# A change to a kernel

A Trainium2 kernel in raw Bass. Each change is traced through the code before it is run; then its result is given, and at the end why.

## The inputs

From the reference program:

~~~python
D_MODEL = 1024
BATCH = 1
SEQ = 1024
DEPTH = 1
DEC_BATCH = 8
DEC_SEQ = 1
PAST_LEN = 4096
PAGE_SIZE = 128
N_META = 16
SSD_HEADS = 8
SSD_HEAD_DIM = 64
SSD_WIDTH = SSD_HEADS * SSD_HEAD_DIM
SSD_GROUPS = 2
D_STATE = 64
CONV_W = 4
CONV_DIM = SSD_WIDTH + 2 * SSD_GROUPS * D_STATE
SSD_CHUNK = 128
MLA_HEADS = 8
QK_NOPE = 64
QK_ROPE = 32
QK_DIM = QK_NOPE + QK_ROPE
V_DIM = 64
MLA_WIDTH = MLA_HEADS * V_DIM
Q_LORA = 384
KV_LORA = 256
ROPE_THETA = 10000.0
Q_BLOCK = 128
ATTN_SCALE = QK_DIM ** -0.5
D_FF = -(-8 * D_MODEL // (3 * 256)) * 256
EPS = 1e-6
IN_COLS = SSD_WIDTH + CONV_DIM + SSD_HEADS + Q_LORA + KV_LORA + QK_ROPE
IN_SPLITS = (SSD_WIDTH, SSD_WIDTH + CONV_DIM, SSD_WIDTH + CONV_DIM + SSD_HEADS,
             SSD_WIDTH + CONV_DIM + SSD_HEADS + Q_LORA, IN_COLS - QK_ROPE)
kernel_name = 'hybrid_ssd_mla_meta_decoder_step'
~~~

The reference program's inputs, by name, type and shape:

~~~text
x_prompt: float32 [1, 1024, 1024]
x_sample: float32 [8, 1, 1024]
cache_kv_latent: float32 [1, 320, 128, 256]
cache_k_rope: float32 [1, 320, 128, 32]
state_conv: float32 [1, 8, 3, 768]
state_ssm: float32 [1, 8, 8, 64, 64]
page_table: int32 [8, 32]
meta_tokens: float32 [16, 1024]
attn_norm_g: float32 [1, 1024]
w_in: float32 [1, 1024, 1960]
conv_w: float32 [1, 4, 768]
conv_b: float32 [1, 768]
dt_bias: float32 [1, 8]
a_log: float32 [1, 8]
d_skip: float32 [1, 8]
ssd_norm_g: float32 [1, 512]
q_norm_g: float32 [1, 384]
w_uq: float32 [1, 384, 768]
kv_norm_g: float32 [1, 256]
w_ukv: float32 [1, 256, 1024]
q_head_g_nope: float32 [1, 64]
q_head_g_rope: float32 [1, 16]
k_head_g_nope: float32 [1, 64]
k_head_g_rope: float32 [1, 16]
mla_out_g: float32 [1, 512]
w_out: float32 [1, 1024, 1024]
ffn_norm_g: float32 [1, 1024]
w_gate: float32 [1, 1024, 2816]
w_up: float32 [1, 1024, 2816]
w_down: float32 [1, 2816, 1024]
~~~

## The kernel

This version passes the check below. Parts that the changes do not touch are left out, as marked.

~~~python
import math
from contextlib import ExitStack
import concourse.bass as bass
from concourse import mybir
F32 = mybir.dt.float32
F32R = mybir.dt.float32r
I32 = mybir.dt.int32
ALU = mybir.AluOpType
ACT = mybir.ActivationFunctionType
AXX = mybir.AxisListType.X
RMAX = bass.bass_isa.ReduceOp.max
ds = bass.ds
P = 128
# ... lines 14 to 23 left out
SW = SH * SP_
CONV = SW + 2 * SG * SN
CT = CONV // P
H, NOPE, ROPE, VD = 8, 64, 32, 64
HALF = ROPE // 2
QK = NOPE + ROPE
QL, KL = 384, 256
# ... lines 31 to 37 left out
SCALE = QK ** -0.5
NEG = -1e30
KM = (SW + H * VD) // P
# ... lines 41 to 66 left out
    shape.insert(axis, n)
    return ap.unsqueeze(axis).to_broadcast(shape)
# ... lines 69 to 74 stand in the diff
    def sem(name):
        sems.append(nc.alloc_semaphore("t_" + name))
        return sems[-1]
    ps = ctx.enter_context(nc.psum_tensor("t_ps", [P, 8, 512], F32))
    w_in = regions.wide.views()("t_w_in", [P, KD, IN])
    stout, rawl = sb("stout", [P, 2, P]), sb("rawl", [3, CONV])
    ys, lat, kr, v = sb("ys", [P, SW]), sb("lat", [P, KL]), sb("kr", [P, ROPE]), sb("v", [P, SW])
    qT, kT = sb("qT", [QK, H, P]), sb("kT", [QK, H, P])
    assert nc.sbuf_base <= regions.wide.base + 4 * (2 * H * T + KD * (SEQ + NS))
    w_uq = sb("w_uq", [P, QL // P, H * QK])
    w_ukv = sb("w_ukv", [P, KL // P, H * (NOPE + VD)])
# ... lines 86 to 91 left out
    gqk = sb("gqk", [QK, 1])
    gk = sb("gk", [QK, 1])
# ... lines 94 to 115 left out
    conv = sb("conv", [P, CT, P])
    ex = sb("ex", [P, CT, P])
# ... lines 118 to 132 left out
    clT = sb("clT", [P, 5, P])
    q = sb("q", [P, H, QK])
    qsq = sb("qsq", [P, H, QK])
    k = sb("k", [P, H, QK])
    ksq = sb("ksq", [P, H, NOPE])
    rp = sb("rp", [P, 4, H, HALF])
# ... lines 139 to 148 left out
    xbc_ready0 xbc_ready1 xbc_copied0 xbc_copied1 z_ready z_copied dq_ready dq_copied kv_ready kv_copied
    halo_done conv_done conv_exp conv_silu z_exp z_silu dt_in dt_exp dt_w dt_ln dt_done ud_ready
    cl_squared cl_rstd cl_normed clT_ready0 clT_ready1 clT_copied0 clT_copied1
    xs_ready bT_ready xs_copied bn_copied acs_ready acs_copied bc_ready bc_taken cb_ready cb_taken
    seg_done seg_exp last_exp decay_in decay_exp cz_ready att_ready xdt_ready xw_ready dx_ready
    yd_ready yo_ready st_ready yd_taken yo_taken st_taken state_done
    q_ready kvu_ready q_copied kn_squared v_copied kn_taken kr_done kr_squared q_roped q_squared qk_sums qk_rstd
    q_normed k_normed qT_ready0 qT_ready1 kT_ready0 kT_ready1 qT_copied0 qT_copied1 kT_copied0 kT_copied1
    y_done y_squared y_rstd y_normed
    sconv_ready sconv_copied rawn_ready rawn_copied rawl_ready rawl_copied stout_ready stout_copied""".split()
    S = {n: sem(n) for n in names}
# ... lines 160 to 166 left out
    def out(ins, name):
        ins.then_inc(S[name], 1)
    def rows(t):
        return ODD if isinstance(t, int) and t == 0 else P
    def after(eng, name, n):
        if not (isinstance(n, int) and n <= 0):
            eng.wait_ge(S[name], n)
# ... lines 174 to 178 left out
    def _(sp):
# ... lines 180 to 191 left out
        def store(t):
# ... lines 193 to 198 left out
            for lo, hi, at, prompt in pieces:
                dst = a["kv_latent_prompt"][0, 0, ds(at, hi - lo), :] if prompt else a["kv_latent_sample"][0, :, 0, :]
                sp.dma_start(dst, lat[lo:hi, :]).then_inc(stored["lat"], 16)
# ... lines 202 to 234 left out
        for dst, name in ((gqk, "q"), (gk, "k")):
            load_small(dst[0:NOPE, :], a[name + "_head_g_nope"].rearrange("o d -> d o"))
            for j in range(2):
                load_small(dst[NOPE + j * HALF:NOPE + (j + 1) * HALF, :], a[name + "_head_g_rope"].rearrange("o d -> d o"))
        sp.dma_start(w_uq[:, :, :], a["w_uq"][0].rearrange("(k p) n -> p k n", p=P)).then_inc(up_weights, 16)
# ... lines 240 to 281 left out
    def _(pool):
# ... lines 283 to 285 left out
        def norm_x(t):
            R = rows(t)
            after(pool, "x_squared", t + 1)
# ... lines 289 to 306 left out
        def rope(dst, src, tmp, t, R, heads):
            c, sn = cs_now[0:R, 0:HALF], cs_now[0:R, HALF:2 * HALF]
            if heads:
                c, sn = bc(c, H, 1), bc(sn, H, 1)
                x1, x2, d1, d2 = src[:, :, 0:HALF], src[:, :, HALF:ROPE], dst[:, :, 0:HALF], dst[:, :, HALF:ROPE]
            else:
                x1, x2, d1, d2 = src[:, 0:HALF], src[:, HALF:ROPE], dst[:, 0:HALF], dst[:, HALF:ROPE]
            pool.tensor_tensor(out=tmp[0], in0=x1, in1=c, op=ALU.mult)
            pool.tensor_tensor(out=tmp[1], in0=x2, in1=sn, op=ALU.mult)
            pool.tensor_tensor(out=tmp[2], in0=x1, in1=sn, op=ALU.mult)
# ... lines 317 to 323 stand in the diff
            out(rstd(stc[0:R, 2:4], stc[0:R, 0:2]), "cl_rstd")
            pool.wait_ge(S["conv_silu"], t + 1)
            out(pool.tensor_tensor(out=cz[:, :, 0:R], in0=bc(conv[:, CT - 1, 0:R], SG, 1), in1=gmask[:, :, 0:R],
                                   op=ALU.mult), "cz_ready")
            pool_steps(pool, pool.tensor_copy(cs_now[:, :], cs[:, ds(t, 1), :].rearrange("p o d -> p (o d)")))
            free(pool, "kr", t)
            pool.wait_ge(S["kv_copied"], t + 1)
            out(rope(kr[0:R, :], kv[p][0:R, KL:N_KV], [krt[0:R, j, :] for j in range(4)], t, R, False), "kr_done")
            pool.wait_ge(S["dt_done"], t + 1)
            out(pool.tensor_tensor(out=ud[0:C, :, 0:C], in0=bc(upper[0:C, 0:C], SH, 1),
                                   in1=bc(dts[0:C, DTA, :], C, 2), op=ALU.mult), "ud_ready")
# ... lines 335 to 340 stand in the diff
                                   in1=bc(dts[0:C, DEC, :], SP_, 2), op=ALU.mult), "xw_ready")
            pool.wait_ge(S["seg_exp"], t + 1)
            pool.wait_ge(S["cb_taken"], t + 1)
            for g in range(SG):
                ins = pool.tensor_tensor(out=seg[0:C, 4 * g:4 * g + 4, 0:C], in0=seg[0:C, 4 * g:4 * g + 4, 0:C],
                                         in1=bc(cbm[0:C, g, 0:C], 4, 1), op=ALU.mult)
# ... lines 347 to 354 stand in the diff
                                                in1=stq[0:R, 4 * H:4 * H + 1].to_broadcast([R, H]), op=ALU.add))
            out(rstd(stq[0:R, 2 * H:4 * H], stq[0:R, 0:2 * H]), "qk_rstd")
            pool.wait_ge(S["qk_rstd"], t + 1)
            out(pool.tensor_tensor(out=q[0:R, :, :], in0=q[0:R, :, :], in1=bc(stq[0:R, 2 * H:3 * H], QK, 2),
                                   op=ALU.mult), "q_normed")
            out(pool.tensor_tensor(out=k[0:R, :, NOPE:QK], in0=bc(kr[0:R, :], H, 1),
# ... lines 361 to 374 stand in the diff
        act.dma_start(attn_g[:, :], a["attn_norm_g"].rearrange("o (k p) -> p (o k)", p=P)).then_inc(gain_loaded, 16)
        def copy(dst, src, name):
            out(act.activation(dst, src, ACT.Copy), name)
        def square_x(t, c, p):
            R = rows(t)
# ... lines 380 to 383 left out
            after(act, "x_normed", t)
            out(act.activation(junk[0:R, :], x[p][0:R, :], ACT.Square, scale=D ** -0.5,
                               accum_out=stx[0:R, 0:1]), "x_squared")
        def copy_xT(t):
            R = rows(t)
            after(act, "kv_ready", t)
            for j in range(2):
                act.wait_ge(S[f"xT_ready{j}"], t + 1)
                copy(xT[:, 4 * j:4 * j + 4, 0:R], ps[:, j, 0:4 * R].rearrange("p (k r) -> p k r", r=R), f"xT_copied{j}")
        def copy_xbc(t, p):
            R = rows(t)
            after(act, "halo_done", t)
            act.wait_ge(S["xbc_ready0"], t + 1)
            copy(raw[p][:, 0:4, 3:3 + R], ps[:, 2, 0:4 * R].rearrange("p (k r) -> p k r", r=R), "xbc_copied0")
            act.wait_ge(S["xbc_ready1"], t + 1)
            copy(raw[p][:, 4:6, 3:3 + R], ps[:, 3, 0:2 * R].rearrange("p (k r) -> p k r", r=R), "xbc_copied1")
            act.wait_ge(S["z_ready"], t + 1)
            after(act, "y_done", t - 1)
            copy(z[p][0:R, :], ps[0:R, 0, :], "z_copied")
        def copy_rest(t, p):
            R = rows(t)
            act.wait_ge(S["dq_ready"], t + 1)
            copy(dq[p][0:R, :], ps[0:R, 1, 0:N_DQ], "dq_copied")
            act.wait_ge(S["kv_ready"], t + 1)
            copy(kv[p][0:R, :], ps[0:R, 2, 0:N_KV], "kv_copied")
        def exp_conv(t):
            R = rows(t)
            act.wait_ge(S["conv_done"], t + 1)
            out(act.activation(ex[:, :, 0:R], conv[:, :, 0:R], ACT.Exp, scale=-1.0), "conv_exp")
# ... lines 413 to 419 left out
        copy(rawn[:, 4 * P:], ps[32:32 + ODD, 5, 0:2 * P], "rawn_copied")
        act.wait_ge(S["z_ready"], 1)
        copy(z[0][0:ODD, :], ps[64:64 + ODD, 0, :], "z_copied")
        act.wait_ge(S["dq_ready"], 1)
        copy(dq[0][0:ODD, :], ps[96:96 + ODD, 1, 0:N_DQ], "dq_copied")
        act.wait_ge(S["kv_ready"], 1)
        copy(kv[0][0:ODD, :], ps[32:32 + ODD, 2, 0:N_KV], "kv_copied")
        act.wait_ge(S["sconv_ready"], 1)
        copy(sT[:, :, :], ps[:, 3, 0:CT * N_TAPS].rearrange("p (c r) -> p c r", c=CT), "sconv_copied")
        act.wait_ge(S["xbc_ready0"], 1)
        copy(raw[0][:, 0:4, 3:3 + ODD], ps[:, 6, 0:4 * ODD].rearrange("p (k r) -> p k r", r=ODD), "xbc_copied0")
# ... lines 431 to 436 stand in the diff
            act.wait_ge(S["dt_in"], t + 1)
# ... lines 438 to 445 left out
            if after_it:
# ... lines 447 to 456 stand in the diff
            act.activation(dts[0:C, EACS, :], ps[0:C, 7, 0:SH], ACT.Exp)
            copy(dts[0:C, ACS, :], ps[0:C, 7, 0:SH], "acs_copied")
            act.wait_ge(S["bc_ready"], t + 1)
            last = ps[:, 6:8, 0:4 * C].rearrange("p b (h i) -> p b h i", i=C)[:, :, :, C - 1]
            out(act.activation(dts[:, DLAST, :].rearrange("p (b h) -> p b h", b=2), last, ACT.Exp), "last_exp")
            act.wait_ge(S["decay_in"], t + 1)
            out(act.activation(dts[0:C, DEC, :], dts[0:C, DIN, :], ACT.Exp), "decay_exp")
            act.wait_ge(S["seg_done"], t + 1)
            out(act.activation(seg[0:C, :, 0:C], seg[0:C, :, 0:C], ACT.Exp), "seg_exp")
            if ahead:
                square_x(t + 2, c + 1, p)
# ... lines 468 to 477 stand in the diff
            copy(v[0:R, :].rearrange("p (b h d) -> p b h d", b=2, d=VD), up[:, :, :, NOPE:NOPE + VD], "v_copied")
            act.wait_ge(S["kr_done"], t + 1)
            out(act.activation(junk_kr[0:R, :], kr[0:R, :], ACT.Square, scale=QK ** -0.5,
                               accum_out=stq[0:R, 4 * H:4 * H + 1]), "kr_squared")
            act.wait_ge(S["q_roped"], t + 1)
            out(act.activation(qsq[0:R, :, :], q[0:R, :, :], ACT.Square, scale=QK ** -0.5), "q_squared")
            if ahead:
# ... lines 485 to 492 left out
            for j, b in ((0, 5), (1, 4)):
                act.wait_ge(S[f"kT_ready{j}"], t + 1)
                copy(kT[:, 4 * j:4 * j + 4, 0:R], ps[0:QK, b, 0:4 * R].rearrange("p (h r) -> p h r", r=R), f"kT_copied{j}")
        exp_conv(0)
        iteration(0, 0, 0, True, True)
        act.wait_ge(stored["odd"], 16 * N_ODD_STORES)
        with act.Fori(0, 3) as i:
            act_steps.begin(i, ACT_TWO)
            iteration(i * 2 + 1, i, 1, True, True)
            iteration(i * 2 + 2, i + 1, 0, True, True)
            act_steps.end(3)
        iteration(7, 3, 1, False, True)
        iteration(8, 4, 0, False, False)
        act.wait_ge(S["rawl_ready"], 1)
        act.activation(rawl[:, 0:4 * P], ps[0:3, 6, :], ACT.Copy)
        copy(rawl[:, 4 * P:], ps[0:3, 7, 0:2 * P], "rawl_copied")
        act.wait_ge(S["stout_ready"], 1)
        copy(stout[:, :, :], ps[:, 5, 0:2 * P].rearrange("p (b n) -> p b n", b=2), "stout_copied")
    @block.vector
    def _(dve):
        def add_one_reciprocal(ap):
            dve_steps(dve, dve.tensor_scalar(ap, ap, 1.0, None, ALU.add))
            dve_steps(dve, dve.reciprocal(ap, ap))
        def norm_x(t, p):
            R = rows(t)
# ... lines 518 to 529 left out
        def convolve(t, p):
            R = rows(t)
# ... lines 532 to 536 left out
            dve.wait_ge(S["xbc_copied1"], t + 1)
            for kk in range(4):
                for j in range(CT):
# ... lines 540 to 543 left out
                    for lo, hi, src in parts:
                        o = conv[:, j, lo:hi]
# ... lines 546 to 550 left out
                if kk < 3:
                    dve_steps(dve, ins)
# ... lines 553 to 558 stand in the diff
            C = META if odd else P
            dve.wait_ge(S["dq_copied"], t + 1)
            out(dve.tensor_tensor(out=dts[0:R, V, :], in0=dq[p][0:R, 0:SH], in1=dt_b[0:R, :], op=ALU.add), "dt_in")
            dve.wait_ge(S["dt_exp"], t + 1)
# ... lines 563 to 576 stand in the diff
            dve_steps(dve, dve.tensor_scalar(dts[0:R, V, :], dts[0:R, V, :], 0.0, None, ALU.max))
            dve_steps(dve, dve.tensor_tensor(out=dts[0:R, DT, :], in0=dts[0:R, V, :], in1=dts[0:R, LN, :], op=ALU.add))
# ... lines 579 to 583 left out
            dve.wait_ge(S["last_exp"], t + 1)
# ... lines 585 to 590 left out
            out(ins, "seg_done")
            dve.wait_ge(S["cb_ready"], t + 1)
            out(dve.tensor_tensor(out=cbm[0:C, :, 0:C], in0=ps[0:C, 5, 2 * P:2 * P + 2 * C].rearrange("p (g i) -> p g i", g=SG),
                                  in1=bc(upper[0:C, 0:C], SG, 1), op=ALU.mult), "cb_taken")
            dve.wait_ge(S["z_exp"], t + 1)
            add_one_reciprocal(zex[0:R, :])
            out(dve.tensor_tensor(out=z[p][0:R, :], in0=z[p][0:R, :], in1=zex[0:R, :], op=ALU.mult), "z_silu")
            if ahead:
                norm_x(t + 2, p)
            if after_it:
# ... lines 601 to 613 left out
            dve_steps(dve, dve.tensor_tensor(out=y[0:C, :], in0=y[0:C, :], in1=dx[0:C, :], op=ALU.add))
            out(dve.tensor_tensor(out=y[0:C, :], in0=y[0:C, :], in1=z[p][0:C, :], op=ALU.mult), "y_done")
# ... lines 616 to 622 stand in the diff
            dve.wait_ge(S["last_exp"], t + 1)
            half = [slice(0, SN), slice(SN, P)]
# ... lines 625 to 633 left out
            for j, b in ((0, 7), (1, 6)):
                dve.wait_ge(S[f"qT_ready{j}"], t + 1)
                out(dve.tensor_scalar(qT[:, 4 * j:4 * j + 4, 0:R], ps[0:QK, b, 0:4 * R].rearrange("p (h r) -> p h r", r=R),
# ... lines 637 to 647 left out
        for kd in range(QL // P):
            ins = dve.tensor_scalar(w_uq[:, kd, :], w_uq[:, kd, :], qn_g[:, kd:kd + 1], None, ALU.mult)
        out(ins, "up_folded")
        dve_steps(dve, dve.tensor_tensor(out=gqk[:, :], in0=gqk[:, :], in1=gk[:, :], op=ALU.mult))
        iteration(0, 0, True, True)
        dve.wait_ge(stored["odd"], 16 * N_ODD_STORES)
        with dve.Fori(0, 3) as i:
            dve_steps.begin(i, DVE_TWO)
            iteration(i * 2 + 1, 1, True, True)
            iteration(i * 2 + 2, 0, True, True)
            dve_steps.end(3)
        iteration(7, 1, False, True)
        iteration(8, 0, False, False)
    @block.tensor
    def _(pe):
        def product(dst, lhsT, rhs, name):
            for n, (l, r) in enumerate(zip(lhsT, rhs)):
                ins = pe.matmul(dst, l, r, start=(n == 0), stop=(n == len(lhsT) - 1))
            if name:
                out(ins, name)
        def turn(dst, srcs, name):
            for d, src in zip(dst, srcs):
                ins = pe.transpose(d, src, ident[0:src.shape[0], 0:src.shape[0]])
            out(ins, name)
        def turn_x(t, p):
            R = rows(t)
            pe.wait_ge(S["x_normed"], t + 1)
            for j, before in ((0, "z_copied"), (1, "dq_copied")):
                after(pe, before, t)
                turn([ps[:, j, n * R:(n + 1) * R] for n in range(4)],
                     [x[p][0:R, kd * P:(kd + 1) * P] for kd in range(4 * j, 4 * j + 4)], f"xT_ready{j}")
        def project_xbc(t, j, cts, before):
            R = rows(t)
            pe.wait_ge(S["xT_copied0"], t + 1)
            pe.wait_ge(S["xT_copied1"], t + 1)
            after(pe, before, t)
            for n, ct in enumerate(cts):
                product(ps[:, 2 + j, n * R:(n + 1) * R],
                        [w_in[:, kd, C_XBC + ct * P:C_XBC + (ct + 1) * P] for kd in range(KD)],
                        [xT[:, kd, 0:R] for kd in range(KD)], f"xbc_ready{j}" if ct == cts[-1] else None)
        def project_x(t):
            project_xbc(t, 0, range(0, 4), "kv_copied")
        def project_bcz(t):
            R = rows(t)
            project_xbc(t, 1, range(4, 6), "xbc_copied1")
            product(ps[0:R, 0, :], [xT[:, kd, 0:R] for kd in range(KD)], [w_in[:, kd, 0:SW] for kd in range(KD)], "z_ready")
        def project_rest(t):
            R = rows(t)
            for b, lo, n, name in ((1, C_DT, N_DQ, "dq_ready"), (2, C_KV, N_KV, "kv_ready")):
                if b == 2:
# ... lines 698 to 703 stand in the diff
            if after_it:
                project_bcz(t + 1)
            pe.wait_ge(S["cl_normed"], t + 1)
# ... lines 707 to 718 stand in the diff
            product(ps[0:C, 7, 0:SH], [upper[0:C, 0:C]], [dts[0:C, DTA, :]], "acs_ready")
            pe.wait_ge(S["ud_ready"], t + 1)
# ... lines 721 to 723 left out
            for b in range(2):
                product(ps[:, 6 + b, 0:4 * C], [ones[0:C, :]], [ud[0:C, 4 * b:4 * b + 4, 0:C]], "bc_ready" if b else None)
            pe.wait_ge(S["cz_ready"], t + 1)
            pe.wait_ge(S["bn_copied"], t + 1)
            product(ps[0:C, 5, 2 * P:2 * P + 2 * C], [conv[:, 4, 0:C]], [cz[:, :, 0:C]], "cb_ready")
            if after_it:
# ... lines 730 to 746 stand in the diff
            pe.wait_ge(S["att_ready"], t + 1)
            pe.wait_ge(S["q_copied"], t + 1)
            for h in range(SH):
# ... lines 750 to 755 stand in the diff
                project_x(t + 2)
            pe.wait_ge(S["xw_ready"], t + 1)
            pe.wait_ge(S["yd_taken"], t + 1)
            product(ps[:, 4, :], [bn[0:C, 0:P]], [xw[0:C, :]], "st_ready")
# ... lines 760 to 765 stand in the diff
            pe.wait_ge(S["k_normed"], t + 1)
            for j, b, before in ((0, 5, "yo_taken"), (1, 4, "state_done")):
                pe.wait_ge(S[before], t + 1)
                turn([ps[0:QK, b, n * R:(n + 1) * R] for n in range(4)],
# ... lines 770 to 783 left out
        turn([ps[:, 3, n * N_TAPS:(n + 1) * N_TAPS] for n in range(CT)],
             [sconv[:, n * P:(n + 1) * P] for n in range(CT)], "sconv_ready")
        pe.wait_ge(S["rawn_copied"], 1)
        turn([ps[:, 6, n * ODD:(n + 1) * ODD] for n in range(4)], [rawn[:, n * P:(n + 1) * P] for n in range(4)], "xbc_ready0")
        turn([ps[:, 7, n * ODD:(n + 1) * ODD] for n in range(2)], [rawn[:, n * P:(n + 1) * P] for n in range(4, CT)],
             "xbc_ready1")
        pe.wait_ge(S["xbc_copied1"], 1)
# ... lines 791 to 793 left out
        iteration(0, 0, True, True)
        with pe.Fori(0, 3) as i:
            iteration(i * 2 + 1, 1, True, True)
            iteration(i * 2 + 2, 0, True, True)
        iteration(7, 1, False, True)
        iteration(8, 0, False, False)
        pe.wait_ge(S["qT_copied1"], NT + 1)
        turn([ps[0:3, 6 + n // 4, n % 4 * P:(n % 4 + 1) * P] for n in range(CT)],
             [raw[0][:, n, P:P + 3] for n in range(CT)], "rawl_ready")
        pe.wait_ge(S["kT_copied0"], NT + 1)
        turn([ps[:, 5, n * P:(n + 1) * P] for n in range(2)], [state[:, n * P:(n + 1) * P] for n in range(2)], "stout_ready")
# ... lines 805 to 809 left out
class Regions:
# ... lines 811 to 817 left out
    def add(self, nc, ctx):
        self.n_hi = self.arena(ctx, "n_hi", KD * (SEQ + NS))
        self.w_hi = self.arena(ctx, "w_hi", KM * D)
        self.rows = self.arena(ctx, "rows", 2 * KD * P)
# ... lines 822 to 836 left out
class QkvLoads:
    EARLY = 4
    def __init__(self, nc, ctx, s, regions):
        self.s = s
        self.q, self.k = regions.n_lo.views()("a_q", [QK, H, T]), regions.w_lo.views()("a_k", [QK, H, T])
        size = 4 * (NT + 1) * H * VD
        self.v = nc.alloc_sbuf_tensor_at("a_v", [P, NT + 1, H * VD], F32, offset=nc.sbuf_top // 32 * 32 - size)
        sem = lambda name: ctx.enter_context(nc.semaphore(name))
        self.loaded = [sem(f"a_loaded{t}") for t in range(5)]
        self.stored = {n: sem("t_stored_" + n) for n in "ys lat kr qT kT v".split()}
# ... lines 847 to 858 left out
class OutWeights:
    def __init__(self, nc, ctx, regions):
# ... lines 861 to 863 left out
        rows = regions.rows.views()
        self.ys = [rows(f"m_ys{i}", [P, SW]) for i in range(2)]
        self.at = [rows(f"m_at{i}", [P, H * VD]) for i in range(2)]
# ... lines 867 to 871 left out
        R, row, att_row = (NS, T, SEQ) if t == 0 else (P, (t - 1) * P + META, (t - 1) * P)
# ... lines 873 to 883 left out
class Pages:
    def __init__(self, nc, ctx, a, s, regions):
# ... lines 886 to 891 left out
        self.wk = sb("wk", [P, 2, H * NOPE])
        self.ident = sb("ident", [P, P])
        self.qn = sb("qn", [NOPE, H, NS])
# ... lines 895 to 897 left out
    def load_ids_and_weights(self, sp):
        sp.dma_start(self.ids[:, :], self.a["page_table"].rearrange("b n -> (b n)").unsqueeze(0)).then_inc(self.ids_loaded, 16)
        ukv = self.a["w_ukv"][0].rearrange("(c p) (h x) -> p c h x", p=P, x=NOPE + VD)
        for c in range(2):
            sp.dma_start(by_head(self.wk[:, c, :], NOPE), ukv[:, c, :, 0:NOPE]).then_inc(self.w_loaded, 16)
        sp.dma_start(self.qn[:, :, :], self.s["qT"][:, 0:NOPE, T:TOK].rearrange("h d b -> d h b")).then_inc(self.w_loaded, 16)
        for j in range(GP):
            sp.dma_start(self.qr[j * ROPE:(j + 1) * ROPE, :, :],
                         self.s["qT"][:, NOPE:QK, T:TOK].rearrange("h d b -> d h b")).then_inc(self.w_loaded, 16)
# ... lines 907 to 916 left out
def attention_block(nc, s, pages, regions, qkv):
# ... lines 918 to 944 left out
    ps = ctx.enter_context(nc.psum_tensor("a_ps", [P, 8, 512], F32))
# ... lines 946 to 949 left out
    at_rows = regions.rows.views()
# ... lines 951 to 956 left out
    att = sb("att", [P, NT, H * VD])
    atail = sb("atail", [P, H // HT, VD])
# ... lines 959 to 997 left out
    def _(sp):
# ... lines 999 to 1007 left out
        for name in ("lat", "kr"):
            sp.wait_ge(qkv.stored[name], 16 * (NT + 2))
        pages.load(sp, 1, 1)
        def store_heads(t, h0, h1):
            lo = META if t == 0 else 0
            cols = slice(h0 * VD, h1 * VD)
            sp.dma_start(s["att"][t * P + lo - META:(t + 1) * P - META, cols], att[lo:P, t, cols]).then_inc(att_stored, 16)
        def store_tail(u):
            sp.wait_ge(att_done, outputs(tails[u]))
            for j in range(HT):
                h = u * HT + j
                sp.dma_start(s["att"][SEQ - META:SEQ, h * VD:(h + 1) * VD],
# ... lines 1020 to 1047 left out
    def _(dve):
# ... lines 1049 to 1075 left out
        def finish(j):
# ... lines 1077 to 1080 left out
            cols = slice(heads[0] * VD, (heads[-1] + 1) * VD)
            dve.tensor_tensor(out=by_head(att[:, t, cols], VD), in0=by_head(ps[:, BACK_BANK, 0:len(heads) * VD], VD),
                              in1=bc(l, VD, 2), op=ALU.mult).then_inc(att_done, 1)
        def finish_tail(n):
# ... lines 1085 to 1088 left out
            dve.tensor_scalar(atail[:, u, :], ps[:, O_BANK, 0:VD], l, None, ALU.mult).then_inc(att_done, 1)
# ... lines 1090 to 1135 left out
    def _(pe):
# ... lines 1137 to 1162 left out
        def turn(n):
            pe.wait_ge(exp_done, n + 1)
            for g in range(2):
                if n >= 1:
                    pe.wait_ge(copied[g], first_turns(n) - 1 if g == 0 else n)
                if not is_tail(n):
                    t = units[n][0]
                    cols = [(i * (t + 1) + b) * P for i, h, b in blocks_of(n)[g]]
                else:
                    cols = [(g * 4 + b) * P for b in range(4)]
                for c, lo in enumerate(cols):
                    ins = pe.transpose(ps[:, 6 + g, c * P:(c + 1) * P], prob[n % 2][:, lo:lo + P], ident[:, :])
                ins.then_inc(turned[g], 1)
        def values(j):
# ... lines 1177 to 1181 left out
            for w in range(len(heads_of(j)) // 2):
# ... lines 1183 to 1190 left out
                for b in range(t + 1):
                    for i, h in enumerate(pair):
                        n, g, c = blocks[h][b]
                        pe.wait_ge(copied[g], first_turns(n) if g == 0 else n + 1)
                        for lo in range(0, VD, QT):
                            ins = pe.matmul(ps[i * VD + lo:i * VD + lo + QT, O_BANK, w * P:(w + 1) * P],
                                            v[:, qkv.slot(b), h * VD + lo:h * VD + lo + QT], pt[g][pt_slot(n)][:, c, :],
# ... lines 1198 to 1206 left out
        def tail_values(n):
            u = tails.index(n)
            pe.wait_ge(oT_copied, sum(job[-1] < n for job in jobs))
            def weigh(b, w, src):
                for i in range(HT):
                    h = u * HT + i
                    ins = pe.matmul(ps[i * QT:(i + 1) * QT, O_BANK, 0:VD], src[0:w, i * QT:(i + 1) * QT],
                                    v[0:w, qkv.slot(b), h * VD:(h + 1) * VD], start=(b == 0), stop=(b == NT))
# ... lines 1215 to 1225 left out
        for n in range(K + BACK):
            if 2 <= n < K + 2:
                turn(n - 2)
# ... lines 1229 to 1238 left out
class Decode:
    def __init__(self, nc, ctx, a, s, pages, regions):
# ... lines 1241 to 1253 left out
        self.wv = tail("s_b_wv", [P, 2, H * VD])
        self.q1, self.k1 = tail("s_b_q1", [NS, H, QK]), tail("s_b_k1", [NS, H, QK])
        self.gq, self.gk = tail("s_b_gq", [NS, QK]), tail("s_b_gk", [NS, QK])
        self.v1, self.oup = tail("s_b_v1", [NS, H * VD]), tail("s_b_oup", [NS, H * VD])
# ... lines 1258 to 1266 left out
        self.S = {n: sem(n) for n in names}
        self.pool_steps, self.dve_steps = Steps(sem("pool_steps"), "samples pool"), Steps(sem("dve_steps"), "samples dve")
    def out(self, ins, name):
        ins.then_inc(self.S[name], 1)
# ... lines 1271 to 1274 left out
    def load_new(self, sp):
        a, s = self.a, self.s
        ukv = a["w_ukv"][0].rearrange("(c p) (h x) -> p c h x", p=P, x=NOPE + VD)
        for c in range(2):
            sp.dma_start(self.wv[:, c, :].rearrange("p (h x) -> p h x", x=VD), ukv[:, c, :, NOPE:]).then_inc(self.new_loaded, 16)
# ... lines 1280 to 1282 left out
        for dst, n in ((self.gq, "q"), (self.gk, "k")):
            sp.dma_start(dst[:, 0:NOPE], a[n + "_head_g_nope"].to_broadcast([NS, NOPE])).then_inc(self.new_loaded, 16)
            for j in range(2):
                sp.dma_start(dst[:, NOPE + j * HALF:NOPE + (j + 1) * HALF],
# ... lines 1287 to 1319 left out
        S, ps, ssq, sraw, rs, steps = self.S, self.ps, self.ssq[p], self.sraw[p], self.rs, self.dve_steps
# ... lines 1321 to 1359 left out
    def merge(self, dve):
        S, steps, row = self.S, self.dve_steps, lambda i: self.mg[:, i, :]
# ... lines 1362 to 1371 left out
        dve.tensor_tensor(out=by_head(self.v1[:, :], VD), in0=by_head(self.v1[:, :], VD), in1=bc(row(self.ER), VD, 2), op=ALU.mult)
        dve.wait_ge(S["up_ready"], 1)
        steps(dve, dve.tensor_tensor(out=by_head(self.oup[:, :], VD), in0=by_head(self.ps[0:NS, 7, :], VD),
                                     in1=bc(row(self.AR), VD, 2), op=ALU.mult))
# ... lines 1376 to 1402 left out
    def up(self, pe):
        pe.wait_ge(self.new_loaded, 16 * self.N_NEW)
        pe.wait_ge(self.S["oT_copied"], NS + 1)
        for h in range(H):
            for c in range(2):
                ins = pe.matmul(self.ps[0:NS, 7, h * VD:(h + 1) * VD], self.oLT[:, c, h, :], self.wv[:, c, h * VD:(h + 1) * VD],
                                start=(c == 0), stop=(c == 1))
        self.out(ins, "up_ready")
def samples_block(nc, a, s, pages, regions, weights, d):
# ... lines 1412 to 1416 left out
    ps = d.ps
# ... lines 1418 to 1423 left out
    wk_hi = sb("wk_hi", [P, 2, H * NOPE], F32R)
    wk_lo = sb("wk_lo", [P, 2, H * NOPE], F32R)
    wkT = regions.rows.views()("s_b_wkT", [NOPE, H, 2, P])
    qabs = sb("qabs", [P, 2 + GP, NS, HP])
    qab = [sb(f"qab{i}", [P, 2 + GP, HP]) for i in range(2)]
    ksq = [sb(f"ksq{i}", [P, H * NOPE]) for i in range(2)]
# ... lines 1430 to 1442 left out
    S, pool_steps, dve_steps = d.S, d.pool_steps, d.dve_steps
# ... lines 1444 to 1446 left out
    def after(eng, name, n):
        if not (isinstance(n, int) and n <= 0):
            eng.wait_ge(S[name], n)
    @block.sync
    def _(sp):
        ukv = a["w_ukv"][0].rearrange("(c p) (h x) -> p c h x", p=P, x=NOPE + VD)
# ... lines 1453 to 1489 left out
    def _(act):
        act.wait_ge(w_loaded, 16 * N_W)
        out(act.activation(wk_hi[:, :, :], wk[:, :, :], ACT.Copy), "wk_hi_done")
        for j in (0, 2):
            act.wait_ge(S["wkT_ready"], j + 1)
            out(act.activation(wkT[:, 2 * j:2 * j + 2, :, :].rearrange("p h c l -> p (h c l)"), ps[0:NOPE, 4 + j, :], ACT.Copy), "wkT_copied")
        HIGH_AFTER = {(6, 1): 2, (7, 1): 5}
        def high_parts(b, g):
            gg = d.group_of(b, g)
            after(act, "sum_done", gg - 1)
# ... lines 1500 to 1503 left out
        def slot(b, p, g, ahead, behind):
            gg = d.group_of(b, g)
            if ahead:
# ... lines 1507 to 1509 left out
            for j in range(GP):
# ... lines 1511 to 1514 left out
                out(act.activation(ksq[j % 2][:, :], ps[:, 3 + j % 2, :], ACT.Square, scale=QK ** -0.5), "sq_done")
# ... lines 1516 to 1553 left out
    def _(pool):
        def rope_squares(b, p):
            for g in range(NG):
                pool.wait_ge(lat_loaded[p][g], (b - p + 2) * (GP * 16))
            after(pool, "krs_done", b)
# ... lines 1559 to 1566 left out
        def slot(b, p, g, ahead, behind):
            if ahead:
# ... lines 1569 to 1624 left out
    def _(dve):
# ... lines 1626 to 1635 left out
        def take_query(b, p):
            after(dve, "sc_ready", (b - 1) * NG)
            out(dve.tensor_scalar(qab[p][:, :, :], qabs[:, :, ds(b, 1), :].rearrange("p c o h -> p c (o h)"),
                                  1.0, None, ALU.mult), "qab_ready")
        def rope_sums(b):
            dve.wait_ge(S["krsq_done"], b + 1)
            dve_steps(dve, dve.tensor_reduce(d.krs[:, :], krsq[:, :, :], AXX, ALU.add))
            out(dve.tensor_scalar(d.krs[:, :], d.krs[:, :], 1.0 / QK, EPS, ALU.mult, ALU.add), "krs_done")
        def slot(b, p, g, ahead, behind):
            gg = d.group_of(b, g)
            if ahead:
# ... lines 1647 to 1650 left out
            for j in range(GP):
                dve.wait_ge(S["sq_done"], gg * GP + j + 1)
                out(dve.tensor_reduce(ssq[p][:, GP * g + j, :], by_head(ksq[j % 2][:, :], NOPE), AXX, ALU.add), "red_done")
# ... lines 1654 to 1663 left out
        for j in (1, 3):
            dve.wait_ge(S["wkT_ready"], j + 1)
            out(dve.tensor_copy(wkT[:, 2 * j:2 * j + 2, :, :].rearrange("p h c l -> p (h c l)"), ps[0:NOPE, 4 + j, :]), "wkT_copied")
# ... lines 1667 to 1707 left out
    def _(pe):
        pe.wait_ge(w_loaded, 16 * N_W)
        for j in range(4):
            for n in range(4):
                h, c = 2 * j + n // 2, n % 2
                ins = pe.transpose(ps[0:NOPE, 4 + j, n * P:(n + 1) * P], wk[:, c, h * NOPE:(h + 1) * NOPE], pages.ident[:, :])
            out(ins, "wkT_ready")
        def turn(b, p, g):
            gg = d.group_of(b, g)
            pe.wait_ge(lat_loaded[p][g], (b - p + 2) * (GP * 16))
            page = lambda j, lo, hi: latn[p][:, GP * g + j, lo:hi]
            for bank in range(2):
                after(pe, "l_done", 2 * gg + bank - 1)
                for c in range(2):
                    for j in range(2):
                        at = (c * 2 + j) * P
                        ins = pe.transpose(ps[:, bank, at:at + P], page(2 * bank + j, c * P, (c + 1) * P), pages.ident[:, :])
                out(ins, "t_ready")
            after(pe, "tc_copied", gg)
            out(pe.transpose(ps[:, 2, 0:P], krn[p][:, GP * g:GP * (g + 1), :].rearrange("p j d -> p (j d)"), pages.ident[:, :]), "tc_ready")
        def slot(b, p, g, ahead, behind):
            gg = d.group_of(b, g)
            if ahead:
                nb, ng = following(b, g)
                turn(nb, p if ng else 1 - p, ng)
# ... lines 1733 to 1750 left out
            after(pe, "sc_copied", gg)
# ... lines 1752 to 1768 left out
        turn(0, 0, 0)
# ... lines 1770 to 1787 left out
class UpWeights:
    def __init__(self, nc, ctx, regions):
# ... lines 1790 to 1792 left out
        self.raw = regions.rows.views()("gu_raw", [P, 2, KD, P])
# ... lines 1794 to 1807 left out
def mixing_block(nc, a, s, h, nT_hi, nT_lo, up, regions, weights, d):
# ... lines 1809 to 1811 left out
    ps = d.ps
    AW = H * VD
# ... lines 1814 to 1818 left out
    at_halves = up.halves.views()
# ... lines 1820 to 1828 left out
    S = {x: sem(x) for x in names}
    pool_steps, dve_steps = Steps(sem("pool_steps"), "mixing pool"), Steps(sem("dve_steps"), "mixing dve")
    block = ctx.enter_context(nc.Block())
    def out(ins, name):
        ins.then_inc(S[name], 1)
    def after(eng, name, count):
        if count > 0:
            eng.wait_ge(S[name], count)
    def tile(i):
        return i + 1 if i < LAST else 0
    def rows(i):
        return NS if i == LAST else P
# ... lines 1841 to 1843 left out
    def _(sp):
# ... lines 1845 to 1857 left out
        up.load(sp, a, 0)
    @block.gpsimd
    def _(pool):
# ... lines 1861 to 1863 left out
        def att_rstd(i):
            pool.wait_ge(S["at_squared"], i + 1)
            out(rstd(st_at[i % 2], rows(i)), "at_rstd")
        def low_parts(i):
            R = rows(i)
# ... lines 1869 to 1877 left out
        for i in range(NT + 1):
# ... lines 1879 to 1882 left out
            if i < LAST:
                pool.wait_ge(S["h_squared"], i + 1)
                out(rstd(st[i % 2], rows(i)), "h_rstd")
        up.low(pool, 0, 0, 0)
    @block.scalar
    def _(act):
# ... lines 1889 to 1906 left out
        for i in range(NT + 1):
# ... lines 1908 to 1918 left out
            if i == LAST:
                act.wait_ge(up.loaded, 32)
# ... lines 1921 to 2069 left out
def ffn_block(nc, a, ps, h, nT_hi, nT_lo, up, regions):
# ... lines 2071 to 2097 left out
    S = {x: sem(x) for x in names}
    dve_steps, pool_steps = Steps(sem("dve_steps"), "ffn dve"), Steps(sem("pool_steps"), "ffn pool")
    block = ctx.enter_context(nc.Block())
    def out(ins, name):
        ins.then_inc(S[name], 1)
# ... lines 2103 to 2114 left out
    def _(sp):
        def load_up(f):
            col = f * P if known(f) else sp.snap(f * P)
            sp.wait_ge(up.lo_done, f * 2)
# ... lines 2119 to 2258 left out
    def _(pe):
        def hidden(f, fi):
            for c in range(NC):
# ... lines 2262 to 2272 left out
                for j, name in enumerate(("gate_ready", "up_ready")):
                    if c == 0:
                        pe.wait_ge(up.lo_done, f * 2 + j + 1)
# ... lines 2276 to 2315 left out
def program(nc, a):
# ... lines 2317 to 2322 left out
    with nc.allow_non_contiguous_dma(reason="small vectors into columns"):
        with ExitStack() as kept, ExitStack() as both:
# ... lines 2325 to 2336 left out
            up = UpWeights(nc, kept, regions)
# ... lines 2338 to 2373 left out
~~~

## The check

Each version is built for the chip and then run in the instruction-level simulator with its race detector on. The run must end, and the outputs must be finite and agree with the reference within bounds. A version can fail by a data race, a semaphore race, a deadlock, NaN or inf, wrong values, a read of memory that it has not written, or a refusal by the build. The simulator fills memory that was never written with NaN and refuses most reads of bytes that still belong to an earlier tile.

## Change 1, to the kernel above

~~~diff
--- before.py
+++ after.py
@@ -69,6 +69,7 @@
 def by_head(ap, width):
     return ap.rearrange("p (h d) -> p h d", d=width)
 def tiles_block(nc, a, s, regions, loads):
+    Q_BANK, U_BANK = {True: 4, False: 0}, {True: 6, False: 2}
     ctx = ExitStack()
     sb = lambda name, shape: ctx.enter_context(nc.sbuf_tensor("t_" + name, shape, F32))
     sems = []
@@ -317,7 +318,11 @@
             pool_steps(pool, pool.tensor_tensor(out=tmp[3], in0=x2, in1=c, op=ALU.mult))
             pool.tensor_tensor(out=d1, in0=tmp[0], in1=tmp[1], op=ALU.subtract)
             return pool.tensor_tensor(out=d2, in0=tmp[2], in1=tmp[3], op=ALU.add)
-        def iteration(t, p, ahead):
+        def rope_q(t):
+            R = rows(t)
+            pool.wait_ge(S["q_copied"], t + 1)
+            out(rope(q[0:R, :, NOPE:QK], q[0:R, :, NOPE:QK], [rp[0:R, j, :, :] for j in range(4)], t, R, True), "q_roped")
+        def iteration(t, p, ahead, after_it):
             R = rows(t)
             C = META if R == ODD else P
             pool.wait_ge(S["cl_squared"], t + 1)
@@ -335,6 +340,8 @@
             pool.wait_ge(S["xs_copied"], t + 1)
             out(pool.tensor_tensor(out=by_head(dx[0:C, :], SP_), in0=by_head(xs[0:C, :], SP_),
                                    in1=bc(d_skip[0:C, :], SP_, 2), op=ALU.mult), "dx_ready")
+            if not after_it:
+                rope_q(t)
             pool.wait_ge(S["decay_exp"], t + 1)
             pool.wait_ge(S["xdt_ready"], t + 1)
             out(pool.tensor_tensor(out=by_head(xw[0:C, :], SP_), in0=by_head(xdt[0:C, :], SP_),
@@ -347,8 +354,8 @@
             out(ins, "att_ready")
             if ahead:
                 norm_x(t + 2)
-            pool.wait_ge(S["q_copied"], t + 1)
-            out(rope(q[0:R, :, NOPE:QK], q[0:R, :, NOPE:QK], [rp[0:R, j, :, :] for j in range(4)], t, R, True), "q_roped")
+            if after_it:
+                rope_q(t)
             pool.wait_ge(S["qk_sums"], t + 1)
             pool.wait_ge(S["kr_squared"], t + 1)
             pool_steps(pool, pool.tensor_tensor(out=stq[0:R, H:2 * H], in0=stq[0:R, H:2 * H],
@@ -361,14 +368,14 @@
                                    in1=bc(stq[0:R, 3 * H:4 * H], ROPE, 2), op=ALU.mult), "k_normed")
             pool.wait_ge(S["y_squared"], t + 1)
             out(rstd(sty[0:C, 2:4], sty[0:C, 0:2]), "y_rstd")
-        iteration(0, 0, True)
+        iteration(0, 0, True, True)
         with pool.Fori(0, 3) as i:
             pool_steps.begin(i, POOL_TWO)
-            iteration(i * 2 + 1, 1, True)
-            iteration(i * 2 + 2, 0, True)
+            iteration(i * 2 + 1, 1, True, True)
+            iteration(i * 2 + 2, 0, True, True)
             pool_steps.end(3)
-        iteration(7, 1, False)
-        iteration(8, 0, False)
+        iteration(7, 1, False, True)
+        iteration(8, 0, False, False)
     @block.scalar
     def _(act):
         act.preload_act_table_set("natural_log_exp_and_others")
@@ -431,6 +438,11 @@
         act.wait_ge(S["xbc_ready1"], 1)
         copy(raw[0][:, 4:6, 3:3 + ODD], ps[:, 7, 0:2 * ODD].rearrange("p (k r) -> p k r", r=ODD), "xbc_copied1")
         copy_xT(1)
+        def copy_q(t, after_it):
+            R = rows(t)
+            b = Q_BANK[after_it]
+            act.wait_ge(S["q_ready"], t + 1)
+            copy(q[0:R, :, :].rearrange("p (b h) d -> p b (h d)", b=2), ps[0:R, b:b + 2, 0:4 * QK], "q_copied")
         def iteration(t, c, p, ahead, after_it):
             R = rows(t)
             C = META if R == ODD else P
@@ -447,10 +459,15 @@
                 copy_xbc(t + 1, 1 - p)
             act.wait_ge(S["clT_ready0"], t + 1)
             copy(clT[:, 0:4, 0:R], ps[:, 4, 0:4 * R].rearrange("p (k r) -> p k r", r=R), "clT_copied0")
+            if not after_it:
+                act.wait_ge(S["clT_ready1"], t + 1)
+                copy(clT[:, 4, 0:R], ps[:, 5, 0:R], "clT_copied1")
+                copy_q(t, after_it)
             act.wait_ge(S["xs_ready"], t + 1)
             copy(xs[0:R, :], ps[0:R, 6, :], "xs_copied")
             act.wait_ge(S["bT_ready"], t + 1)
-            copy(clT[:, 4, 0:R], ps[:, 5, 0:R], "clT_copied1")
+            if after_it:
+                copy(clT[:, 4, 0:R], ps[:, 5, 0:R], "clT_copied1")
             nb = 2 if R == ODD else 1
             copy(bn[0:R, 0:nb * P], ps[0:R, 5, P:(1 + nb) * P], "bn_copied")
             act.wait_ge(S["acs_ready"], t + 1)
@@ -468,10 +485,10 @@
             if after_it:
                 copy_rest(t + 1, 1 - p)
                 exp_conv(t + 1)
-            act.wait_ge(S["q_ready"], t + 1)
-            copy(q[0:R, :, :].rearrange("p (b h) d -> p b (h d)", b=2), ps[0:R, 4:6, 0:4 * QK], "q_copied")
+            if after_it:
+                copy_q(t, after_it)
             act.wait_ge(S["kvu_ready"], t + 1)
-            up = ps[0:R, 6:8, :].rearrange("p b (h d) -> p b h d", d=NOPE + VD)
+            up = ps[0:R, U_BANK[after_it]:U_BANK[after_it] + 2, :].rearrange("p b (h d) -> p b h d", d=NOPE + VD)
             out(act.activation(ksq[0:R, :, :].rearrange("p (b h) d -> p b h d", b=2), up[:, :, :, 0:NOPE],
                                ACT.Square, scale=QK ** -0.5), "kn_squared")
             free(act, "v", t)
@@ -553,6 +570,11 @@
             out(ins, "conv_done")
             if odd:
                 out(dve.tensor_copy(raw[0][:, :, P:P + 3], raw[0][:, :, META:META + 3]), "halo_done")
+        def silu(t):
+            R = rows(t)
+            dve.wait_ge(S["conv_exp"], t + 1)
+            add_one_reciprocal(ex[:, :, 0:R])
+            out(dve.tensor_tensor(out=conv[:, :, 0:R], in0=conv[:, :, 0:R], in1=ex[:, :, 0:R], op=ALU.mult), "conv_silu")
         def iteration(t, p, ahead, after_it):
             R = rows(t)
             odd = R == ODD
@@ -563,14 +585,15 @@
             dve_steps(dve, dve.tensor_scalar(dts[0:R, W, :], dts[0:R, U, :], 1.0, None, ALU.add))
             out(dve.scalar_tensor_tensor(out=dts[0:R, W1, :], in0=dts[0:R, W, :], scalar=-1.0, in1=dts[0:R, U, :],
                                          op0=ALU.add, op1=ALU.subtract), "dt_w")
-            dve.wait_ge(S["conv_exp"], t + 1)
-            add_one_reciprocal(ex[:, :, 0:R])
-            out(dve.tensor_tensor(out=conv[:, :, 0:R], in0=conv[:, :, 0:R], in1=ex[:, :, 0:R], op=ALU.mult), "conv_silu")
+            if after_it:
+                silu(t)
             dve.wait_ge(S["cl_rstd"], t + 1)
             free(dve, "lat", t)
             dve.tensor_scalar(cq[0:R, :], dq[p][0:R, SH:N_DQ], stc[0:R, 2:3], None, ALU.mult)
             out(dve.scalar_tensor_tensor(out=lat[0:R, :], in0=kv[p][0:R, 0:KL], scalar=stc[0:R, 3:4], in1=kvn_g[0:R, :],
                                          op0=ALU.mult, op1=ALU.mult), "cl_normed")
+            if not after_it:
+                silu(t)
             dve.wait_ge(S["dt_ln"], t + 1)
             dve.wait_ge(S["dt_w"], t + 1)
             dve.tensor_tensor(out=dts[0:R, LN, :], in0=dts[0:R, LN, :], in1=dts[0:R, W1, :], op=ALU.subtract)
@@ -616,7 +639,8 @@
             dve.wait_ge(S["qk_rstd"], t + 1)
             dve.wait_ge(S["v_copied"], t + 1)
             out(dve.tensor_tensor(out=k[0:R, :, 0:NOPE].rearrange("p (b h) d -> p b h d", b=2),
-                                  in0=ps[0:R, 6:8, :].rearrange("p b (h d) -> p b h d", d=NOPE + VD)[:, :, :, 0:NOPE],
+                                  in0=ps[0:R, U_BANK[after_it]:U_BANK[after_it] + 2, :].rearrange(
+                                      "p b (h d) -> p b h d", d=NOPE + VD)[:, :, :, 0:NOPE],
                                   in1=bc(stq[0:R, 3 * H:4 * H].rearrange("p (b h) -> p b h", b=2), NOPE, 3),
                                   op=ALU.mult), "kn_taken")
             dve.wait_ge(S["st_ready"], t + 1)
@@ -698,6 +722,11 @@
                     pe.wait_ge(S["xbc_copied0"], t + 1)
                 product(ps[0:R, b, 0:n], [xT[:, kd, 0:R] for kd in range(KD)],
                         [w_in[:, kd, lo:lo + n] for kd in range(KD)], name)
+        def queries(t, after_it):
+            R, w = rows(t), 4 * QK
+            for b in range(2):
+                product(ps[0:R, Q_BANK[after_it] + b, 0:w], [clT[:, n, 0:R] for n in range(3)],
+                        [w_uq[:, n, b * w:(b + 1) * w] for n in range(3)], "q_ready" if b else None)
         def iteration(t, p, ahead, after_it):
             R = rows(t)
             C = META if R == ODD else P
@@ -707,12 +736,22 @@
             after(pe, "kT_copied1", t)
             turn([ps[:, 4, n * R:(n + 1) * R] for n in range(4)],
                  [cq[0:R, n * P:(n + 1) * P] for n in range(3)] + [lat[0:R, 0:P]], "clT_ready0")
+            if not after_it:
+                after(pe, "kT_copied0", t)
+                turn([ps[:, 5, 0:R]], [lat[0:R, P:2 * P]], "clT_ready1")
+                pe.wait_ge(S["clT_copied0"], t + 1)
+                pe.wait_ge(S["z_copied"], t + 1)
+                pe.wait_ge(S["dq_copied"], t + 1)
+                queries(t, after_it)
             pe.wait_ge(S["conv_silu"], t + 1)
             after(pe, "qT_copied1", t)
             turn([ps[0:R, 6, n * P:(n + 1) * P] for n in range(4)], [conv[:, n, 0:R] for n in range(4)], "xs_ready")
             nb = 2 if R == ODD else 1
-            after(pe, "kT_copied0", t)
-            turn([ps[:, 5, 0:R]], [lat[0:R, P:2 * P]], "clT_ready1")
+            if after_it:
+                after(pe, "kT_copied0", t)
+                turn([ps[:, 5, 0:R]], [lat[0:R, P:2 * P]], "clT_ready1")
+            else:
+                pe.wait_ge(S["clT_copied1"], t + 1)
             turn([ps[0:R, 5, (1 + n) * P:(2 + n) * P] for n in range(nb)], [conv[:, 4 + n, 0:R] for n in range(nb)], "bT_ready")
             pe.wait_ge(S["dt_done"], t + 1)
             after(pe, "qT_copied0", t)
@@ -730,17 +769,20 @@
                 project_rest(t + 1)
             pe.wait_ge(S["clT_copied0"], t + 1)
             pe.wait_ge(S["clT_copied1"], t + 1)
-            pe.wait_ge(S["cb_taken"], t + 1)
+            if after_it:
+                pe.wait_ge(S["cb_taken"], t + 1)
             if R == ODD:
                 pe.wait_ge(S["up_folded"], 1)
+            if after_it:
+                queries(t, after_it)
+                pe.wait_ge(S["seg_done"], t + 1)
+                pe.wait_ge(S["last_exp"], t + 1)
+            else:
+                pe.wait_ge(S["kv_copied"], t + 1)
+                pe.wait_ge(S["xbc_copied0"], t + 1)
+                pe.wait_ge(S["xbc_copied1"], t + 1)
             for b in range(2):
-                w = 4 * QK
-                product(ps[0:R, 4 + b, 0:w], [clT[:, n, 0:R] for n in range(3)],
-                        [w_uq[:, n, b * w:(b + 1) * w] for n in range(3)], "q_ready" if b else None)
-            pe.wait_ge(S["seg_done"], t + 1)
-            pe.wait_ge(S["last_exp"], t + 1)
-            for b in range(2):
-                product(ps[0:R, 6 + b, :], [clT[:, 3 + n, 0:R] for n in range(2)],
+                product(ps[0:R, U_BANK[after_it] + b, :], [clT[:, 3 + n, 0:R] for n in range(2)],
                         [w_ukv[:, n, b * 512:(b + 1) * 512] for n in range(2)], "kvu_ready" if b else None)
             if ahead:
                 turn_x(t + 2, p)
@@ -750,6 +792,8 @@
                 product(ps[0:C, 4, h * SP_:(h + 1) * SP_], [seg[0:C, h, 0:C]], [xdt[0:C, h * SP_:(h + 1) * SP_]],
                         "yd_ready" if h == SH - 1 else None)
             after(pe, "state_done", t)
+            if not after_it:
+                pe.wait_ge(S["cb_taken"], t + 1)
             for g in range(SG):
                 product(ps[0:C, 5, 256 * g:256 * (g + 1)], [cz[:, g, 0:C]], [state[:, :]], "yo_ready" if g else None)
             if ahead:
@@ -760,6 +804,9 @@
             pe.wait_ge(S["q_normed"], t + 1)
             pe.wait_ge(S["kn_taken"], t + 1)
             pe.wait_ge(S["v_copied"], t + 1)
+            if not after_it:
+                pe.wait_ge(S["seg_done"], t + 1)
+                pe.wait_ge(S["last_exp"], t + 1)
             for j, b in ((0, 7), (1, 6)):
                 turn([ps[0:QK, b, n * R:(n + 1) * R] for n in range(4)],
                      [q[0:R, 4 * j + n, :] for n in range(4)], f"qT_ready{j}")
~~~

### Trace

**1. Hunks in order.**
- `Q_BANK`, `U_BANK`: two dicts keyed by `after_it`. The q product uses banks 4,5 (True) or 0,1 (False); the up product uses 6,7 or 2,3.
- Pool: `rope_q` is split out. With `after_it` False it runs after `dx_ready`. `iteration` gains a fourth argument, and all five calls supply it.
- ACT: `copy_q` is split out. On False, `clT[:, 4]` and q are copied before `xs`, with a new wait on `clT_ready1`. `up` uses the dict.
- DVE: `silu` is split out and on False follows `cl_normed`. The `k` read uses the dict.
- PE: `queries` is split out. On False it runs before the `xs` transposes, `clT_ready1` also moves up, and the waits on `cb_taken`, `seg_done` and `last_exp` move later.

Only `iteration(8, ..., False, False)` takes the new path. Tile 8 has R = P, since `rows` returns ODD only for int 0.

**2. Do tiles 0 to 7 change?** With True, q is in 4:6 and up is in 6:8. `queries` follows `cb_taken` and `up_folded`, and `seg_done` and `last_exp` are waited before the up product, which is the old order. `silu`, `rope_q` and `copy_q` stay at their old sites. The step counters inside `Fori` see the same number of steps. Nothing differs there.

**3. Can the counts awaited at t = 8 be reached?** PE waits for 9 on `z_copied`, `dq_copied`, `kv_copied`, `xbc_copied0` and `xbc_copied1`. Each has one increment in the ACT prologue for tile 0. `copy_xbc(t + 1, ...)` and `copy_rest(t + 1, ...)` then run under `after_it` for t = 0..7, giving eight more, so nine in all. `clT_ready1` is raised once per tile by PE, nine in all and in program order, so ACT's wait for 9 is met only by the last. No other engine increments it. These counts agree.

**4. Does PE against ACT form a cycle at t = 8?** PE: wait `cl_normed`, turn bank 4 (`clT_ready0`), wait `kT_copied0` ≥ 8, turn bank 5 (`clT_ready1`), wait `clT_copied0`, `z_copied`, `dq_copied`, then q products (`q_ready`). ACT: wait `clT_ready0`, copy; wait `clT_ready1`, copy; wait `q_ready`, copy q; then wait `xs_ready`. Each PE wait is satisfied by an ACT copy whose own wait lies earlier on PE. The z and dq copies belong to ACT's iteration 7. PE then waits `conv_silu`, which needs no ACT work beyond `conv_exp` of tile 8, issued in iteration 7. No cycle arises.

**5. DVE order: can `silu` after `cl_normed` starve someone?** DVE now waits `cl_rstd` ≥ 9 before giving `conv_silu`. Pool's printed order is wait `cl_squared`, give `cl_rstd`, then `pool.wait_ge(S["conv_silu"], t + 1)`, so Pool gives first. PE needs `cl_normed` before it needs `conv_silu`, matching the new DVE order. `cl_squared` is raised in ACT lines 438 to 445, which are left out. The printed lines around them wait on `dt_in` and `clT_ready0`; `dt_in` and `dt_w` are both given by DVE before the moved code. No printed line makes ACT need `conv_silu` there.

**6. Pool: does `rope_q` before the `decay_exp` wait block?** It waits `q_copied` ≥ 9, given by ACT before `xs_copied`, and Pool has already waited `xs_copied`. So the wait is met at once. `cs_now` was loaded for this tile earlier in the iteration, and `rp` is passed only by `rope_q`, still once per tile. `q_roped` comes earlier than ACT needs it.

**7. Is q overwritten while tile 7 still uses it?** ACT's copy waits `q_ready` = 9. On PE the tile 8 products follow tile 7's `qT` turns, which waited `q_normed`. The Trainium skill's TensorE page says matmuls start and complete in program order, so the transposes have read q. Pool's scaling of q precedes them through `q_normed`, and ACT's square precedes that through the sums. The early copy is ordered.

**8. Banks 0 and 1 for q.** Their last users are z (bank 0) and dq (bank 1) of tile 8, read by ACT under `z_copied` and `dq_copied`; both are awaited at 9. The xT turns for tile 8 were consumed before those projections. No `turn_x` follows, since `ahead` is False. Operands: `clT[:, 0:3]` is covered by `clT_copied0`; `w_uq` was folded before tile 0's products. Each bank gets a single product of 384 columns with `start` on its first matmul, so no other open accumulation group's bits in these banks are disturbed.

**9. Banks 2 and 3 for up.** Prior users are xbc (2,3) and kv (2) of tile 8, and PE waits `kv_copied`, `xbc_copied0` and `xbc_copied1`. `clT[:, 3]` and `clT[:, 4]` are covered by `clT_copied0` and `clT_copied1`. ACT reads 2:4 after `kvu_ready`. DVE reads 2:4 after `v_copied`, and `v_copied` follows both ACT reads on that FIFO, so the two do not meet in one bank. No later printed product in this block writes 2 or 3.

**10. Bank 5 sequence.** `clT_ready1` writes columns 0:128 and ACT reads them. The else branch's `pe.wait_ge(S["clT_copied1"], t + 1)` stands before the bT turns write the same bank. `bn_copied` precedes the cb product. DVE reads cb, and the yo product now waits `cb_taken` itself. `kT` into bank 5 still waits `yo_taken`. There is no simultaneous access by bank.

**11. Bank 4.** ACT reads clT from it; PE passes `clT_copied0` before yd overwrites it. The wait on `q_copied` before yd is harmless. `st` waits `yd_taken` and `kT` waits `state_done`, as before.

**12. Banks 6 and 7 with the delayed waits.** These hold xs, acs and bc; DVE reads bc until `seg_done` and ACT reads the last column until `last_exp`. With up gone to 2,3, the next writers are the `qT` turns into 7 and 6. Before them stand the new waits on `seg_done` and `last_exp`, both ≥ 9. Those are given without needing `qT`, so no deadlock. The final `rawl` turns follow `qT_copied1`.

**13. Remaining buffers.** ACT's early `clT[:, 4]` write follows PE's tile 7 reads, since `clT_ready1` of tile 8 comes later on PE. `ksq` and `qsq` of tile 7 were summed before `qk_rstd`, then `k_normed` and the tile 7 `kT` turns, which precede tile 8's products on PE. In `silu`, `conv` and `ex` are read after `conv_exp`; its internal steps go through `dve_steps`. No operand shape changes, and Pool gains no PSUM access.

**14. Weighing.** No fault follows from the printed lines. The riskiest new access is the up product into banks 2 and 3 for tile 8, closed by `pe.wait_ge(S["kv_copied"], t + 1)` with the two xbc waits. Next is `qT` into banks 6 and 7, closed by the moved `seg_done` and `last_exp` waits. The residual doubt is the omitted ACT lines before `clT_ready0`. The forecast is that the version passes.

Verdict before the run: it passes the check (chance of passing: 88 in 100).

### Result

The version passed the check. It also gave the right result on a Trainium2 chip.

## Why change 1 passed

A near version failed with a data race:

~~~text
PsumBankConflict: PSUM bank conflict (core 0): PE WRITE(t_ps) and the earlier Activation READ(t_ps) both use PSUM bank 5, partitions 0-31, and nothing orders them: the earlier instruction is Activation instruction #286 and engine PE is only synchronized with Activation instructions through #285.
Prior Instruction I-994 : ACT Activation wait:S[t_clT_ready1]>=9 out=[dt.float32@t_clT_set+512:[[640, 128], [1, 128]]] in=[dt.float32@t_ps_set+2560:[[4096, 128], [1, 128]], 0, 1, 0] func=ActivationFunctionType.Copy  update:S[t_clT_copied1]++1
[cut]
~~~

From that version to this one:

~~~diff
--- before.py
+++ after.py
@@ -751,4 +751,6 @@
                 after(pe, "kT_copied0", t)
                 turn([ps[:, 5, 0:R]], [lat[0:R, P:2 * P]], "clT_ready1")
+            else:
+                pe.wait_ge(S["clT_copied1"], t + 1)
             turn([ps[0:R, 5, (1 + n) * P:(2 + n) * P] for n in range(nb)], [conv[:, 4 + n, 0:R] for n in range(nb)], "bT_ready")
             pe.wait_ge(S["dt_done"], t + 1)
~~~

The version holds because the last tile's new bank 5 order is closed. With `after_it` false, ACT no longer copies `clT[:, 4]` after `bT_ready`. It runs `act.wait_ge(S["clT_ready1"], t + 1)` and reads `ps[:, 5, 0:R]` while PE, but for the else branch, is free to go on to the `bT_ready` turns, which write other columns of the same bank.

Without the else branch, nothing on PE's path waits for that read: `clT_copied0` covers only the earlier copy, and the q product reads only `clT` blocks 0 to 2. The near version shows this. Its message names the ACT read of bank 5 that waits `S[t_clT_ready1]>=9` and raises `t_clT_copied1`, Activation #286, with PE synchronized only through #285 (likely the `clT_copied0` copy). The PE write is not named; it is likely the bT turns. The one differing line, `pe.wait_ge(S["clT_copied1"], t + 1)`, orders it.

For the other tiles, ACT waits `bT_ready` before the copy, so both bank 5 writes precede the read. The rule comes from the message and the PSUM page: two engines may not touch one bank and quadrant together, disjoint columns included.

The trace in hindsight. The forecast was right. Step 10 decided it, quoting the `clT_copied1` wait before the bT turns. Step 4 is false in "Each PE wait is satisfied by an ACT copy": `cl_normed`, listed there, is raised by DVE; its order is sound as step 5 traces, so no cycle follows. Step 4 is also false in "which needs no ACT work beyond `conv_exp` of tile 8": before `conv_silu`, DVE passes its waits on `dt_exp` and `cl_rstd` of tile 8, and these likely rest on ACT's work in the left-out lines after its `dt_in` wait. Those lines stand before ACT's `clT_ready0` wait, so still no cycle arises. The other counts stand: nine increments each of `z_copied`, `dq_copied`, `kv_copied` and the two xbc copies. Step 5 rested on left-out lines for where `cl_squared` is raised, step 12 for DVE's read of the bc banks, and step 13 for the tile 7 sums. The run settles the doubt about ACT's omitted lines.

To carry over. When one engine's read of a PSUM bank is moved ahead of another engine's later write to other columns of that bank in the same quadrant, check that the writer waits, directly or through another engine, for that read's own completion count or that of a later compute instruction or drain on the same engine, not only for an earlier copy.
